# Reordering the weight slots of the up side in the fast FFN pairs, with matching accumulation flags

A Trainium2 kernel in raw Bass, reviewed for correctness before it was run.

## The reference

~~~python
import math
import jax, jax.numpy as jnp
from jax import lax
import numpy as np
D_MODEL = 2048
BATCH = 1
SEQ = 256
DEPTH = 1
DIFF_HEADS = 8
DIFF_HEAD_DIM = 64
DIFF_V_DIM = 2 * DIFF_HEAD_DIM
DIFF_WIDTH = DIFF_HEADS * DIFF_V_DIM
SWA_Q_HEADS = 16
SWA_KV_HEADS = 4
SWA_GROUP = SWA_Q_HEADS // SWA_KV_HEADS
SWA_HEAD_DIM = 64
SWA_WIDTH = SWA_Q_HEADS * SWA_HEAD_DIM
SWA_KV_WIDTH = SWA_KV_HEADS * SWA_HEAD_DIM
WINDOW = 128
Q_BLOCK = 128
D_FF = 5504
NORM_EPS = 1e-6
N_BRANCHES = 2
NEG_INF = -1e30
COL_SIZES = (DIFF_WIDTH, DIFF_WIDTH, DIFF_WIDTH, SWA_WIDTH, SWA_KV_WIDTH, SWA_KV_WIDTH, N_BRANCHES * D_MODEL)
IN_COLS = DIFF_WIDTH * 3 + SWA_WIDTH + 2 * SWA_KV_WIDTH + N_BRANCHES * D_MODEL
kernel_name = "hybrid_diffattn_swa_sink_gated_macaron"
def rmsnorm(x, g):
    xf = x.astype(jnp.float32)
    y = xf * lax.rsqrt(jnp.mean(xf * xf, axis=-1, keepdims=True) + NORM_EPS)
    return (y * g.astype(jnp.float32)).astype(x.dtype)
def alibi_slopes(n):
    return jnp.asarray(2.0 ** (-8.0 * np.arange(1, n + 1) / n), dtype=jnp.float32)
def swiglu(h, w_in, w_out):
    gu = h @ w_in
    g, u = jnp.split(gu, 2, axis=-1)
    return (jax.nn.silu(g) * u) @ w_out
def diff_attention(q, k, v, lam_params, subln, lam_init):
    B, S = q.shape[0], q.shape[1]
    nb = S // Q_BLOCK
    scale = DIFF_HEAD_DIM ** -0.5
    q = q.reshape(B, S, DIFF_HEADS, 2, DIFF_HEAD_DIM) * scale
    k = k.reshape(B, S, DIFF_HEADS, 2, DIFF_HEAD_DIM)
    v = v.reshape(B, S, DIFF_HEADS, DIFF_V_DIM)
    lp = lam_params.astype(jnp.float32)
    lam = jnp.exp(jnp.sum(lp[0] * lp[1])) - jnp.exp(jnp.sum(lp[2] * lp[3])) + lam_init
    slopes = alibi_slopes(DIFF_HEADS)
    k_pos = jnp.arange(S, dtype=jnp.int32)
    qb = jnp.moveaxis(q.reshape(B, nb, Q_BLOCK, DIFF_HEADS, 2, DIFF_HEAD_DIM), 1, 0)
    def body(args):
        qi, i = args
        s = jnp.einsum('bqhcd,bkhcd->bhcqk', qi, k).astype(jnp.float32)
        q_pos = i * Q_BLOCK + jnp.arange(Q_BLOCK, dtype=jnp.int32)
        dist_i = q_pos[:, None] - k_pos[None, :]
        dist = dist_i.astype(jnp.float32)
        bias = -slopes[:, None, None, None] * dist
        s = jnp.where(dist_i >= 0, s + bias, NEG_INF)
        p = jax.nn.softmax(s, axis=-1)
        a = p[:, :, 0] - lam * p[:, :, 1]
        return jnp.einsum('bhqk,bkhe->bqhe', a.astype(v.dtype), v)
    o = lax.map(body, (qb, jnp.arange(nb, dtype=jnp.int32)))
    o = jnp.moveaxis(o, 0, 1).reshape(B, S, DIFF_HEADS, DIFF_V_DIM)
    o = rmsnorm(o, subln) * (1.0 - lam_init)
    return o.reshape(B, S, DIFF_WIDTH)
def swa_attention(q, k, v, sinks):
    B, S = q.shape[0], q.shape[1]
    nb = S // Q_BLOCK
    scale = SWA_HEAD_DIM ** -0.5
    qb = (q * scale).reshape(B, nb, Q_BLOCK, SWA_KV_HEADS, SWA_GROUP, SWA_HEAD_DIM)
    kb = k.reshape(B, nb, Q_BLOCK, SWA_KV_HEADS, SWA_HEAD_DIM)
    vb = v.reshape(B, nb, Q_BLOCK, SWA_KV_HEADS, SWA_HEAD_DIM)
    pad = ((0, 0), (1, 0), (0, 0), (0, 0), (0, 0))
    kk = jnp.concatenate([jnp.pad(kb, pad)[:, :-1], kb], axis=2)
    vv = jnp.concatenate([jnp.pad(vb, pad)[:, :-1], vb], axis=2)
    s = jnp.einsum('bnqkgd,bnskd->bnkgqs', qb, kk).astype(jnp.float32)
    blk = jnp.arange(nb, dtype=jnp.int32)[:, None]
    q_pos = blk * Q_BLOCK + jnp.arange(Q_BLOCK, dtype=jnp.int32)[None, :]
    k_pos = blk * Q_BLOCK - Q_BLOCK + jnp.arange(2 * Q_BLOCK, dtype=jnp.int32)[None, :]
    dist_i = q_pos[:, :, None] - k_pos[:, None, :]
    mask = (dist_i >= 0) & (dist_i < WINDOW) & (k_pos[:, None, :] >= 0)
    slopes = alibi_slopes(SWA_Q_HEADS).reshape(SWA_KV_HEADS, SWA_GROUP)
    bias = -slopes[None, :, :, None, None] * dist_i.astype(jnp.float32)[:, None, None]
    s = jnp.where(mask[None, :, None, None], s + bias[None], NEG_INF)
    sink = jnp.broadcast_to(sinks.astype(jnp.float32).reshape(1, 1, SWA_KV_HEADS, SWA_GROUP, 1, 1),
                            s.shape[:-1] + (1,))
    p = jax.nn.softmax(jnp.concatenate([s, sink], axis=-1), axis=-1)[..., :-1]
    o = jnp.einsum('bnkgqs,bnskd->bnqkgd', p.astype(vv.dtype), vv)
    return o.reshape(B, S, SWA_WIDTH)
def setup_inputs(seed: int = 0) -> dict:
    key = jax.random.key(seed)
    ks = jax.random.split(key, 20)
    f32 = jnp.float32
    def w(k, shape, fan_in):
        return jax.random.normal(k, shape, f32) * (fan_in ** -0.5)
    def gain(k, dim):
        return 1.0 + 0.02 * jax.random.normal(k, (DEPTH, dim), f32)
    return {
        "x": jax.random.normal(ks[0], (BATCH, SEQ, D_MODEL), f32),
        "ffn1_norm_pre": gain(ks[1], D_MODEL),
        "ffn1_w_in": w(ks[2], (DEPTH, D_MODEL, 2 * D_FF), D_MODEL),
        "ffn1_w_out": w(ks[3], (DEPTH, D_FF, D_MODEL), D_FF),
        "ffn1_norm_post": gain(ks[4], D_MODEL),
        "mix_norm_pre": gain(ks[5], D_MODEL),
        "w_in": w(ks[6], (DEPTH, D_MODEL, IN_COLS), D_MODEL),
        "diff_lambda": 0.1 * jax.random.normal(ks[7], (DEPTH, 4, DIFF_HEAD_DIM), f32),
        "diff_subln": gain(ks[8], DIFF_V_DIM),
        "swa_sinks": 0.5 * jax.random.normal(ks[9], (DEPTH, SWA_Q_HEADS), f32),
        "w_branch_diff": w(ks[10], (DEPTH, DIFF_WIDTH, D_MODEL), DIFF_WIDTH),
        "w_branch_swa": w(ks[11], (DEPTH, SWA_WIDTH, D_MODEL), SWA_WIDTH),
        "w_out": w(ks[12], (DEPTH, D_MODEL, D_MODEL), D_MODEL),
        "mix_norm_post": gain(ks[13], D_MODEL),
        "ffn2_norm_pre": gain(ks[14], D_MODEL),
        "ffn2_w_in": w(ks[15], (DEPTH, D_MODEL, 2 * D_FF), D_MODEL),
        "ffn2_w_out": w(ks[16], (DEPTH, D_FF, D_MODEL), D_FF),
        "ffn2_norm_post": gain(ks[17], D_MODEL),
    }
def reference(x, ffn1_norm_pre, ffn1_w_in, ffn1_w_out, ffn1_norm_post, mix_norm_pre, w_in,
              diff_lambda, diff_subln, swa_sinks, w_branch_diff, w_branch_swa, w_out,
              mix_norm_post, ffn2_norm_pre, ffn2_w_in, ffn2_w_out, ffn2_norm_post):
    split_idx = []
    acc = 0
    for c in COL_SIZES[:-1]:
        acc += c
        split_idx.append(acc)
    for l in range(DEPTH):
        lam_init = 0.8 - 0.6 * math.exp(-0.3 * l)
        h = rmsnorm(x, ffn1_norm_pre[l])
        x = x + 0.5 * rmsnorm(swiglu(h, ffn1_w_in[l], ffn1_w_out[l]), ffn1_norm_post[l])
        h = rmsnorm(x, mix_norm_pre[l])
        proj = h @ w_in[l]
        dq, dk, dv, sq, sk, sv, gates = jnp.split(proj, split_idx, axis=-1)
        B, S = x.shape[0], x.shape[1]
        sk = sk.reshape(B, S, SWA_KV_HEADS, SWA_HEAD_DIM)
        sv = sv.reshape(B, S, SWA_KV_HEADS, SWA_HEAD_DIM)
        ya = diff_attention(dq, dk, dv, diff_lambda[l], diff_subln[l], lam_init) @ w_branch_diff[l]
        yb = swa_attention(sq, sk, sv, swa_sinks[l]) @ w_branch_swa[l]
        ga, gb = jnp.split(gates, 2, axis=-1)
        y = (jax.nn.sigmoid(ga) * ya + jax.nn.sigmoid(gb) * yb) @ w_out[l]
        x = x + rmsnorm(y, mix_norm_post[l])
        h = rmsnorm(x, ffn2_norm_pre[l])
        x = x + 0.5 * rmsnorm(swiglu(h, ffn2_w_in[l], ffn2_w_out[l]), ffn2_norm_post[l])
    return x
_drawn_inputs = setup_inputs
def setup_inputs(seed=0):
    import zlib
    import numpy as np
    out = dict(_drawn_inputs(seed))
    spreads = {}
    factors = {'ffn1_norm_pre': 3.036,
     'ffn1_norm_post': 4.606,
     'diff_subln': 11.218,
     'swa_sinks': 17.708,
     'mix_norm_post': 10.917,
     'ffn2_norm_pre': 18.579,
     'ffn2_norm_post': 117.278}
    for name, (base, spread) in spreads.items():
        noise = np.random.default_rng([zlib.crc32(name.encode()), seed]).standard_normal(out[name].shape)
        drawn = base * np.exp(spread * noise) if base else spread * noise
        out[name] = __import__('jax').numpy.asarray(drawn.astype(out[name].dtype))
    for name, factor in factors.items():
        out[name] = (out[name] * factor).astype(out[name].dtype)
    return out
~~~

## The kernel before

This version passed the check below.

Parts that the change does not touch are left out, as marked.

~~~python
from contextlib import ExitStack
import numpy as np
import concourse.bass as bass
from concourse import mybir
F32 = mybir.dt.float32
F32R = mybir.dt.float32r
BF16 = mybir.dt.bfloat16
ALU = mybir.AluOpType
ACT = mybir.ActivationFunctionType
AX = mybir.AxisListType
P = 128
CW = 512
D_MODEL, SEQ, D_FF = 2048, 256, 5504
MT = SEQ // P
KT = D_MODEL // P
FT = D_FF // P
HEADS, HD = 8, 64
SWA_HEADS, KV_HEADS = 16, 4
WIDTH = 1024
WINDOW = 128
EPS = 1e-6
LAM_INIT = 0.8 - 0.6 * 1.0
MASKED = 1e34
SUBS = 8
NG = D_MODEL // CW
PAIRS = D_FF // CW
TAIL = D_FF - PAIRS * CW
OUT_GROUPS = [3] * 5 + [4] * 7
assert sum(OUT_GROUPS) == FT
QKV_LOOPS, QKV_CHUNKS, GATE_CHUNKS = 3, 9, 8
UNITS = 16
LEAD = 3
FAST = 2
FAST_PAIRS = range(1, 9)
STD, CROSS, CORNER, SHARED = range(4)
def pair_slots(i):
    gate = [(STD, g) for g in range(4)]
    up = [(STD, 0), (STD, 1), (STD, 2), (STD, 3)]
    if i in FAST_PAIRS:
        gate = [(STD, 1), (CROSS, 0), (STD, 2), (STD, 3)]
        up = [(STD, 1), (CORNER, 0), (STD, 2), (STD, 3)]
    if i + 1 in FAST_PAIRS:
        up = up[:2] + [(SHARED, 0), up[2], (SHARED, 1), up[3]]
    return gate, up
GATE_AT, UP_AT, FFN_SUBS = [], [], []
for _i in range(PAIRS + 1):
    for _at, _slots in zip((GATE_AT, UP_AT), pair_slots(_i)):
        _at.append(len(FFN_SUBS))
        FFN_SUBS += [(_kind, _arg, _half) for _kind, _arg in _slots for _half in range(2)]
GATE_AT.append(len(FFN_SUBS))
assert len(FFN_SUBS) % 8 == 0
FFN8 = len(FFN_SUBS) // 8
def kind_of(r):
    return FFN_SUBS[r] if 0 <= r < len(FFN_SUBS) else (STD, 0, r % 2)
def sums_count(k, r):
    made = [kind == CROSS or (kind == SHARED and half == 0) for kind, arg, half in FFN_SUBS]
    return k * sum(made) + sum(made[:r + 1])
def fast_count(k, i):
    return len(FAST_PAIRS) * k + len([f for f in FAST_PAIRS if f < i])
A8 = 0
B8 = A8 + FFN8
C8 = B8 + NG * 3
G8 = C8 + QKV_CHUNKS
D8 = G8 + GATE_CHUNKS
E8 = D8 + NG
F8 = E8 + NG
H8 = F8 + FFN8
TOTAL_SUBS = 8 * (H8 + NG * 3)
PC_START = 0
PC_A = PC_START + 8
PC_BC = PC_A + 2 * (PAIRS + 1)
PC_QK = PC_BC + 8
PC_SK = PC_QK + 12
PC_O = PC_SK + 2
PC_D = PC_O + 8
PC_EF = PC_D + 2 * NG
PC_F = PC_EF + 8
NO_SPLIT = 14
PC_PRE, SKIP_PRE = [PC_START, PC_BC, PC_EF], [0, 0, NO_SPLIT]
SC_START, SC_BC, SC_O, SC_EF = 0, 8, 16, 20
U_B = PAIRS + 1
U_C = U_B + 2
U_G = [U_C + 5, U_C + 4]
U_D = [U_C + 9, U_C + 8]
U_E = [U_D[0] + NG, U_D[1] + NG]
U_F = [U_E[0] + 2, U_E[1] + 2]
U_H = [U_F[0] + PAIRS + 1, U_F[1] + PAIRS + 1]
R_PRE = [0, 2, 12]
R_POST = [1, 11, 13]
R_HEAD = 3
ROOTS = 14
ROOT_STEPS = [(n, m) for n in range(ROOTS) for m in ((0, 1) if n in R_POST else (None,))]
def root_count(n, m=None):
    return ROOT_STEPS.index((n, m)) + 1
SKEW = 4
PIECES = [(0, 0), (1, 0), (0, 1), (1, 1), (2, 0), (2, 1), (3, 0), (3, 1)]
UPDATES = [0, 1, 4, 6, 2, 3, 5, 7]
Q_X, Q_Y, Q_O = [0, 16, 48], [8, 40, 56], 24
FULL_SUBS = [[2 * j, 2 * j + 1] for j in range(SUBS)]
ATT_CHUNKS = GATE_CHUNKS + 1
SK_UNIT = 2
O_TURN = 8 * ATT_CHUNKS - 4
def chunk_hooks(hooks, g):
    return {j: (lambda fs=hooks[8 * g + j]: [f() for f in fs]) for j in range(8) if 8 * g + j in hooks}
def out_subs():
    subs, k = [], 0
    for n in OUT_GROUPS:
        subs += [list(range(k, k + 2)), list(range(k + 2, k + n))]
        k += n
    return subs
HIDDEN_SUBS = out_subs()
def head_slope(n, i):
    return float(2.0 ** (-8.0 * (i + 1) / n))
def layer_kernel(nc, x, ffn1_norm_pre, ffn1_w_in, ffn1_w_out, ffn1_norm_post, mix_norm_pre, w_in,
                 diff_lambda, diff_subln, swa_sinks, w_branch_diff, w_branch_swa, w_out,
                 mix_norm_post, ffn2_norm_pre, ffn2_w_in, ffn2_w_out, ffn2_norm_post, out):
    with ExitStack() as ctx:
        base = (nc.sbuf_base + 31) // 32 * 32
        place = [base]
        def region(words):
            at = place[0]
            place[0] += 4 * words
            return at
        def sb(name, shape, dt, at):
            return nc.alloc_sbuf_tensor_at(name, shape, dt, offset=at)
        HALF = KT * P
        r_x = region(MT * D_MODEL)
        r_h = region(4 * HALF)
        r_act = region(2 * FT * SEQ)
        r_raw = region(4 * 4 * CW)
        r_hi = region(4 * 2 * CW)
        r_lo = region(4 * 2 * CW)
        r_stage = region(MT * CW)
        xs = sb("xs", [P, MT, D_MODEL], F32, r_x)
        h_hi = [sb(f"h_hi{m}", [P, KT, P], F32R, r_h + 8 * m * HALF) for m in range(MT)]
        h_lo = [sb(f"h_lo{m}", [P, KT, P], F32R, r_h + 8 * m * HALF + 4 * HALF) for m in range(MT)]
        y = [sb(f"y{m}", [P, D_MODEL], F32, r_h + 8 * m * HALF) for m in range(MT)]
        gain = sb("gain", [P, D_MODEL], F32, r_h + 12 * HALF)
        a_hi = sb("a_hi", [P, FT, SEQ], F32R, r_act)
        a_lo = sb("a_lo", [P, FT, SEQ], F32R, r_act + 4 * FT * SEQ)
        at = r_act
        qk = sb("qk", [P, 24, SEQ], F32, at)
        skt = sb("skt", [P, KV_HEADS, SEQ], F32, at + 4 * 24 * SEQ)
        dv = sb("dv", [P, MT, WIDTH], F32, at + 4 * 28 * SEQ)
        sv = sb("sv", [P, MT, KV_HEADS * HD], F32, at + 4 * 36 * SEQ)
        gates = sb("gates", [P, MT, 2 * D_MODEL], F32, at + 4 * 38 * SEQ)
        sc = sb("sc", [P, 2, 2, 3 * P], F32, at + 4 * 70 * SEQ)
        pt = sb("pt", [P, 2, 2, 3 * P], F32, at + 4 * 76 * SEQ)
        assert 82 * SEQ <= 2 * FT * SEQ
        spare = 4 * (FAST_PAIRS[-1]) * SEQ
        at = r_act + 4 * spare
        comb_hi = sb("comb_hi", [P, 4, FAST, P], F32R, at)
        t2 = sb("t2", [P, FAST, CW], F32, at + 16 * FAST * P)
        rejoined = sb("rejoined", [P, MT, 2 * FAST, P], F32, at + 16 * FAST * P)
        assert 4 * FAST * P + FAST * CW <= FT * SEQ - spare
        at += 4 * FT * SEQ
        comb_lo = sb("comb_lo", [P, 4, FAST, P], F32R, at)
        comb = sb("comb", [P, 4, FAST, P], F32, at + 16 * FAST * P)
        gate_fix = sb("gate_fix", [P, MT, CW], F32, at + 16 * FAST * P)
        assert 4 * FAST * P + max(MT * CW, 4 * FAST * P) <= FT * SEQ - spare
        up_fix = [sb(f"up_fix{m}", [P, CW], F32, r_act + 4 * (spare + m * FT * SEQ) + 16 * FAST * P + 4 * MT * CW)
                  for m in range(MT)]
        assert 4 * FAST * P + (MT + 1) * CW <= FT * SEQ - spare
        at = r_act
        z_hi = sb("z_hi", [P, KT, SEQ], F32R, at)
        z_lo = sb("z_lo", [P, KT, SEQ], F32R, at + 4 * KT * SEQ)
        raw = sb("raw", [P, 4, 4, CW], F32, r_raw)
        w_hi = sb("w_hi", [P, 4, 2, CW], F32R, r_hi)
        w_lo = sb("w_lo", [P, 4, 2, CW], F32R, r_lo)
        stage = sb("stage", [P, MT, CW], F32, r_stage)
        ident = sb("ident", [P, P], F32, region(P))
        dist = sb("dist", [P, 2, 3 * P], F32, region(6 * P))
        junk = sb("junk", [P, CW], BF16, region(CW // 2))
# ... lines 174 to 182 left out
        nsink = sb("nsink", [P, SWA_HEADS], F32, region(16))
        half = sb("half", [P, 2], F32, region(8))
        ssum = sb("ssum", [P, 2], F32, region(8))
        ssq = sb("ssq", [P, MT, NG], F32, region(8))
# ... lines 187 to 198 left out
        ctx.enter_context(nc.sbuf_tensor("arena", [P, (place[0] - base) // 4], F32))
        acc = ctx.enter_context(nc.psum_tensor("acc", [P, 2, MT, CW], F32))
        tp = ctx.enter_context(nc.psum_tensor("tp", [P, 4, CW], F32))
        def sem(name):
            return ctx.enter_context(nc.semaphore(name))
# ... lines 204 to 261 left out
        out_d = out[0].rearrange("(m p) n -> p m n", p=P)
        block = ctx.enter_context(nc.Block())
        @block.sync
        def _(sp):
            def load(b8, j, w, row, tiles, col, width):
                if not (isinstance(b8, int) and 4 * b8 + j < 4):
                    sp.wait_ge(lo_ready, b8 * 8 + (2 * j - 6))
                src = w[row:row + tiles * P, bass.ds(col, width)].rearrange("(k p) n -> p k n", p=P)
                sp.dma_start(raw[:, j % 4, 0:tiles, 0:width], src).then_inc(raw_in[j % 4], 16)
            def chunk(b8, w, col, width=CW):
                for j in range(4):
                    load(b8, j, w, j * 4 * P, 4, col, width)
            def gate_up(b8, w, begun=False):
                def odd_tiles(j, col):
                    sp.wait_ge(lo_ready, 2 * j - 6)
# ... lines 277 to 284 left out
                for i in range(PAIRS + 1):
                    width = CW if i < PAIRS else TAIL
                    for side, first in enumerate((GATE_AT[i], UP_AT[i])):
                        if begun and i == side == 0:
                            continue
                        for j, (kind, arg) in enumerate(pair_slots(i)[side]):
                            j += 4 * b8 + first // 2
                            if kind == STD:
                                load(0, j, w, arg * 4 * P, 4, side * D_FF + i * CW, width)
                            elif kind == SHARED:
                                three_blocks(j, arg, i + 1)
                            else:
# ... lines 297 to 341 left out
            sp.wait_ge(x_new, before + NG)
            sp.dma_start(out_d[:, 0, :], xs[:, 0, :]).then_inc(out_written, 16)
            for q in range(NG):
                sp.wait_ge(x_new, before + NG + q + 1)
                sp.dma_start(out_d[:, 1, q * CW:(q + 1) * CW], xs[:, 1, q * CW:(q + 1) * CW]).then_inc(out_written, 16)
            sp.wait_ge(out_written, 16 * (1 + NG))
        @block.gpsimd
        def _(gp):
            steps = [0]
            def link(ins):
                steps[0] += 1
                ins.then_inc(gp_step, 1)
                gp.wait_ge(gp_step, steps[0])
            link(nc.gpsimd.memset(ident[:], 0.0))
            nc.gpsimd.affine_select(out=ident[:], in_=ident[:], compare_op=ALU.not_equal, fill=1.0, base=0,
                                    pattern=[[-1, P]], channel_multiplier=1).then_inc(consts_made, 1)
            nc.gpsimd.memset(half[:], -0.5).then_inc(consts_made, 1)
            for kind in range(2):
                nc.gpsimd.iota(dist[:, kind, 0:P], pattern=[[-1, P]], base=0, channel_multiplier=1,
                               allow_small_or_imprecise_dtypes=True)
                link(nc.gpsimd.iota(dist[:, kind, P:3 * P], pattern=[[-1, 2 * P]], base=P, channel_multiplier=1,
                                    allow_small_or_imprecise_dtypes=True))
                for lo, n, b in ((0, P, 0), (P, 2 * P, P)):
                    d = dist[:, kind, lo:lo + n]
                    link(nc.gpsimd.affine_select(out=d, in_=d, compare_op=ALU.is_ge, fill=MASKED, base=b,
                                                 pattern=[[-1, n]], channel_multiplier=1))
                    if kind:
                        link(nc.gpsimd.affine_select(out=d, in_=d, compare_op=ALU.is_ge, fill=MASKED,
                                                     base=WINDOW - 1 - b, pattern=[[1, n]],
                                                     channel_multiplier=-1))
            for i, (n, m) in enumerate(ROOT_STEPS):
                gp.wait_ge(var_ready, i + 1)
                if i == 0:
                    gp.wait_ge(consts_made, 2)
                ms = slice(0, MT) if m is None else slice(m, m + 1)
                nc.gpsimd.tensor_tensor(root[:, n, ms], var[:, n, ms], half[:, ms], ALU.pow).then_inc(root_ready, 1)
        @block.tensor
        def _(pe):
            def chunk(b8, par, lhs, subs, width=CW, before=None, at=0, skew=()):
                def products(j, m):
                    if before and (j, m) in before:
                        before[j, m]()
                    if m == 0:
                        if before and j in before:
                            before[j]()
                        pe.wait_ge(lo_ready, b8 * 8 + (at + j + 1))
                    for t, k in enumerate(subs[j]):
                        first = j == 0 and t == 0
                        last = j == len(subs) - 1 and t == len(subs[j]) - 1
                        s = (at + j) % 4
                        wh, wl = w_hi[:, s, t, 0:width], w_lo[:, s, t, 0:width]
                        xh, xl = lhs(k, m)
                        o = acc[:, par, m, 0:width]
                        nc.tensor.matmul(o, xh, wh, start=first, stop=False)
                        nc.tensor.matmul(o, xh, wl, start=False, stop=False)
                        mm = nc.tensor.matmul(o, xl, wh, start=False, stop=last)
                    if m == 1:
                        mm.then_inc(multiplied, 1)
                    elif j == len(subs) - 1 and j in skew and skew[0] > 0:
                        mm.then_inc(tile0_done, 1)
                order = [(j, m) for j in range(len(subs)) if j not in skew for m in range(MT)]
                run = [(j, m) for m in range(MT) for j in skew]
                if skew and skew[0] == 0:
                    order = run + order
                else:
                    order += run
                for j, m in order:
                    products(j, m)
            def from_h(k, m):
                return h_hi[m][:, k, :], h_lo[m][:, k, :]
            def from_a(k, m):
                return a_hi[:, k, m * P:(m + 1) * P], a_lo[:, k, m * P:(m + 1) * P]
            def from_z(k, m):
                return z_hi[:, k, m * P:(m + 1) * P], z_lo[:, k, m * P:(m + 1) * P]
            def turn(src, b, tiles):
                for t in range(tiles):
                    mm = nc.tensor.transpose(tp[:, b, t * P:(t + 1) * P], src(t), ident[:])
                mm.then_inc(turned, 1)
            def turn_stage(pieces, tiles=4):
                pe.wait_ge(piece_out, pieces)
                for m in range(MT):
                    turn(lambda t: stage[:, m, t * P:(t + 1) * P], m, tiles)
            def boundary(pc, ready, src):
                def piece(i):
                    q, m = PIECES[i]
                    ready(i)
                    if i >= 4:
                        pe.wait_ge(piece_out, pc + i - 3)
                    elif pc:
                        pe.wait_ge(piece_out, pc)
                    turn(lambda t: src(4 * q + t, m), bank(i), 4)
                def have(n):
                    pe.wait_ge(piece_out, pc + n)
                def first_two():
                    piece(0)
                    piece(1)
                if pc:
                    start = {(0, 0): lambda: have(1), (2, 0): lambda: have(2),
                             (3, 0): lambda: piece(2), (0, 1): lambda: (piece(3), have(3))}
                else:
                    start = {(0, 0): lambda: (piece(0), have(1)), (1, 0): lambda: piece(1),
                             (2, 0): lambda: (pe.wait_ge(cols_copied, 1), piece(2), piece(3), have(2)),
                             (0, 1): lambda: have(3)}
                return first_two, {
                        **start,
                        (1, 1): lambda: (piece(4), piece(5)), (2, 1): lambda: have(4),
                        (3, 1): lambda: (piece(6), piece(7)),
                        (4, 0): lambda: have(5), (4, 1): lambda: have(6),
                        (6, 0): lambda: have(7), (6, 1): lambda: have(8)}
            def x_tile(k, m):
                return xs[:, m, k * P:(k + 1) * P]
            def gate_up(b8, pc, uses, hooks):
                k = 0 if b8 == A8 else 1
                gate_bank = [acc[:, 0, m, :] for m in range(MT)]
                def turn_last(i):
                    if i - 1 in FAST_PAIRS:
                        pe.wait_ge(stage_ready, 2 * fast_count(k, i))
                    else:
                        pe.wait_ge(acc_free[1], 2 * (uses[1] + i))
                    turn_stage(pc + 2 * (i - 1))
                def block(o, x, s, t, width, first, last):
                    wh, wl = w_hi[:, s % 4, t, 0:width], w_lo[:, s % 4, t, 0:width]
                    nc.tensor.matmul(o[:, 0:width], x[0], wh, start=first, stop=False)
                    nc.tensor.matmul(o[:, 0:width], x[0], wl, start=False, stop=False)
                    return nc.tensor.matmul(o[:, 0:width], x[1], wh, start=False, stop=last)
                def from_comb(c, q):
                    return comb_hi[:, c, q, :], comb_lo[:, c, q, :]
                def side(i, at, slots, banks, shared_banks, before):
                    width = CW if i < PAIRS else TAIL
                    n = 2 * len(slots)
                    for j in range(n):
                        kind, arg, half = kind_of(at + j)
                        s = 8 * b8 + at + j
                        if j in before:
                            before[j]()
                        pe.wait_ge(lo_ready, s + 1)
                        if kind == STD:
                            for m in range(MT):
                                for t in range(2):
                                    mm = block(banks[m], from_h(4 * arg + 2 * half + t, m), s, t, width,
                                               j == t == 0, j == n - 1 and t == 1)
                        elif kind == CROSS:
                            for m in range(MT):
                                mm = block(banks[m], from_h(2 * half + 1, m), s, m, CW, False, False)
                        elif kind == CORNER:
                            mm = block(banks[0], from_comb(3, half), s, 0, CW, False, False)
                        elif half == 0:
                            block(gate_bank[0], from_h(2 * arg, 0), s, 0, CW, arg == 0, arg == FAST - 1)
                            mm = block(shared_banks[0], from_comb(0, arg), s, 1, CW, arg == 0, arg == FAST - 1)
                        else:
                            block(gate_bank[1], from_comb(2, arg), s, 0, CW, arg == 0, arg == FAST - 1)
                            mm = block(shared_banks[1], from_comb(1, arg), s, 1, CW, arg == 0, arg == FAST - 1)
                        mm.then_inc(multiplied, 1)
                def begin_shared(i):
                    pe.wait_ge(acc_free[0], 2 * (uses[0] + i + 1))
                    if i == 0:
                        pe.wait_ge(comb_ready, k + 1)
                        pe.wait_ge(cols_copied, 2)
                    if uses[1] + i > 0:
                        pe.wait_ge(acc_free[1], 2 * (uses[1] + i))
                if uses[0] > 0:
                    pe.wait_ge(acc_free[0], 2 * uses[0])
                chunk(b8, 0, from_h, FULL_SUBS, CW, hooks, skew=range(SKEW))
                for i in range(PAIRS + 1):
                    gate, up = pair_slots(i)
                    if i:
                        if i in FAST_PAIRS:
                            pe.wait_ge(shared_copied, 2 * fast_count(k, i + 1))
                        else:
                            pe.wait_ge(acc_free[0], 2 * (uses[0] + i))
                        side(i, GATE_AT[i], gate, gate_bank, None, {2: lambda: turn_last(i)})
                    if i in FAST_PAIRS:
                        pe.wait_ge(shared_read, fast_count(k, i + 1))
                    elif uses[1] + i > 0:
                        pe.wait_ge(acc_free[1], 2 * (uses[1] + i))
                    begun = up.index((SHARED, 0)) if (SHARED, 0) in up else None
                    side(i, UP_AT[i], up, up_banks(i), up_banks(i + 1),
                         {2 * begun: lambda: begin_shared(i)} if begun else {})
            def turn_tail(pc, uses):
                def hook():
                    pe.wait_ge(acc_free[1], 2 * (uses[1] + PAIRS + 1))
                    turn_stage(pc + 2 * PAIRS, TAIL // P)
                return hook
            def down(b8, uses, lhs, subs, pieces, turn_last=None, turn_first=None):
                def two(t, hook):
                    for par in range(2):
                        pe.wait_ge(acc_free[par], 2 * (uses[par] + t))
                        late = {len(subs) - (3 if len(subs) > 8 else 2): lambda: pe.wait_ge(piece_out, pieces)}
                        if hook and par == 0:
                            late[2] = hook
                        if turn_first and par and t:
                            late[len(subs) - 2, 1] = turn_first
                        chunk(b8 + (2 * t + par) * (len(subs) // 8), par, lhs, subs, before=late,
                              skew=range(len(subs) - SKEW, len(subs)) if par and t else ())
                two(0, turn_last)
                two(1, None)
            def turn_rows(group, n, b):
                nc.tensor.transpose(tp[:, b, 0:n], rows[0:n, group, :], ident[0:n, 0:n]).then_inc(cols_turned, 1)
            def turn_late_rows():
                pe.wait_ge(late_rows_in, 16 * 3)
                turn_rows(1, 2 * KT + 1, 2)
            pe.wait_ge(rows_in, 16)
            pe.wait_ge(consts_made, 1)
            turn_rows(0, KT, 1)
            hooks = boundary(PC_START, lambda i: pe.wait_ge(x_in[PIECES[i][0]], 16), x_tile)[1]
            hooks[7] = turn_late_rows
            gate_up(A8, PC_A, [0, 0], hooks)
            def updated(k):
                def ready(i):
                    pe.wait_ge(x_new, len(UPDATES) * k + UPDATES.index(i) + 1)
                return ready
            turn_first, hooks = boundary(PC_BC, updated(0), x_tile)
            down(B8, [U_B, U_B], from_a, HIDDEN_SUBS, PC_BC, turn_tail(PC_A, [0, 0]), turn_first)
            def turn_qk(c, par, i):
                def hook():
                    pe.wait_ge(acc_free[par], 2 * (U_C + i + 1))
                    turn_stage(PC_QK + 2 * c)
                return hook
            def qk_pair(i, first_hooks):
                for par in range(2):
                    pe.wait_ge(acc_free[par], 2 * (U_C + i))
                    chunk(C8 + 2 * i + par, par, from_h, FULL_SUBS,
                          before={2: turn_qk(2 * i, 0, i)} if par else first_hooks,
                          skew=range(SKEW) if isinstance(i, int) and i + par == 0 else ())
            qk_pair(0, hooks)
            with pe.Fori(1, QKV_LOOPS) as i:
                qk_pair(i, {2: turn_qk(2 * i - 1, 1, i - 1)})
            for c in range(6, QKV_CHUNKS - 1):
                pe.wait_ge(acc_free[c % 2], 2 * (U_C + c // 2))
                chunk(C8 + c, c % 2, from_h, FULL_SUBS, before={2: turn_qk(5, 1, 2)} if c == 6 else None)
            def scores(u):
                qt = u if u < HEADS else 16 + u - HEADS
                if u:
                    pe.wait_ge(score_read, u)
                if u in (0, SK_UNIT + 1):
                    pe.wait_ge(piece_out, PC_SK if u == 0 else PC_O)
                for m in range(MT):
                    for c in range(2):
                        r = slice(c * HD, (c + 1) * HD)
                        kt = qk[r, HEADS + u, :] if u < HEADS else skt[r, (u - HEADS) // 2, :]
                        mm = nc.tensor.matmul(tp[:, 2 + c, m * P:P + 2 * m * P], qk[r, qt, m * P:(m + 1) * P],
                                              kt[:, 0:(m + 1) * P], start=True, stop=True)
                mm.then_inc(scored, 1)
            def turn_p(u):
                pe.wait_ge(mixed, u + 1)
                if u:
                    pe.wait_ge(o_read, u)
                for c in range(1 if u < HEADS else 2):
                    for b in range(3):
                        mm = nc.tensor.transpose(tp[:, c, b * P:(b + 1) * P], sc[:, u % 2, c, b * P:(b + 1) * P],
                                                 ident[:])
                mm.then_inc(p_turned, 1)
            def pv(u):
                pe.wait_ge(p_copied, u + 1)
                if u == 0:
                    pe.wait_ge(acc_free[1], 2 * (U_C + 4))
                for c in range(1 if u < HEADS else 2):
                    n = P if u < HEADS else HD
                    for m in range(MT):
                        o = tp[:, m, 3 * P + c * HD:3 * P + c * HD + n]
                        for k in range(m + 1):
                            v = dv[:, k, u * P:(u + 1) * P] if u < HEADS else \
                                sv[:, k, (u - HEADS) // 2 * HD:(u - HEADS) // 2 * HD + HD]
                            b = m + k
                            mm = nc.tensor.matmul(o, pt[:, u % 2, c, b * P:(b + 1) * P], v,
                                                  start=(k == 0), stop=(k == m))
                mm.then_inc(pv_done, 1)
            hooks = {}
            for u in range(UNITS):
                hooks.setdefault(4 * u, []).append(lambda u=u: scores(u))
            for u in range(UNITS):
                hooks.setdefault(4 * u + 4, []).append(lambda u=u: turn_p(u))
                hooks.setdefault(4 * u + 6, []).append(lambda u=u: pv(u))
            def turn_sk():
                pe.wait_ge(acc_free[0], 2 * (U_C + QKV_CHUNKS // 2 + 1))
                pe.wait_ge(score_read, SK_UNIT + 1)
# ... lines 618 to 641 left out
            def branch(n, first, second, skew=()):
                for par, hk in ((0, first), (1, second)):
                    if not (skew and par == 0):
                        pe.wait_ge(acc_free[par], 2 * (U_D[par] + n))
                    chunk(D8 + n, par, from_h, FULL_SUBS[4 * par:4 * par + 4], before=hk, at=4 * par,
# ... lines 647 to 662 left out
            down(H8, U_H, from_a, HIDDEN_SUBS, PC_F + 2 * (PAIRS + 1), turn_tail(PC_F, U_F))
        @block.scalar
        def _(act):
            def split(b8, j):
                s = j + LEAD
                if isinstance(b8, int) and 8 * b8 + s >= TOTAL_SUBS:
                    return
                g = s // 2
                if s % 2 == 0:
                    act.wait_ge(raw_in[g % 4], b8 * 16 + 16 * (g // 4 + 1))
                elif isinstance(b8, int) and 8 * b8 + s in (1, 3):
                    act.wait_ge(odd_in[g], 16)
                if not (isinstance(b8, int) and 8 * b8 + s < 4):
                    act.wait_ge(multiplied, b8 * 8 + (s - 3))
                nc.scalar.activation(w_hi[:, s % 4], raw[:, g % 4, s % 2 * 2:s % 2 * 2 + 2], ACT.Copy)\
                    .then_inc(hi_ready, 1)
            def steps(b8, n, before=None):
                for j in range(n):
                    if before and j in before:
                        before[j]()
                    split(b8, j)
            def ffn_split(b8, k, p):
                s = 8 * b8 + p + LEAD
                g = s // 2
                kind, arg, half = kind_of(p + LEAD)
                if s % 2 == 0:
                    act.wait_ge(raw_in[g % 4], 16 * (g // 4 + 1))
                if kind in (CROSS, SHARED):
                    act.wait_ge(sums_ready, sums_count(k, p + LEAD))
                if kind == SHARED and half == 1:
                    nc.scalar.activation(t2[:, arg, :], raw[:, g % 4, 3, :], ACT.Copy)
                act.wait_ge(multiplied, s - 3)
                n = 1 if kind == CORNER else 2
                nc.scalar.activation(w_hi[:, s % 4, 0:n], raw[:, g % 4, s % 2 * 2:s % 2 * 2 + n], ACT.Copy)\
                    .then_inc(hi_ready, 1)
# ... lines 698 to 719 left out
            def square(n, src, total):
                if not (isinstance(n, int) and n == 0):
                    act.wait_ge(squared, n)
                nc.scalar.activation(junk[:, 0:src.shape[-1]], src, ACT.Square, accum_out=total)\
# ... lines 724 to 732 left out
            def gate_up(b8, pc, uses, k, hooks):
# ... lines 734 to 744 left out
                for i in range(PAIRS + 1):
# ... lines 746 to 753 left out
                    for m in range(MT):
# ... lines 755 to 758 left out
                        else:
                            nc.scalar.activation(stage[:, m, 0:width], acc[:, 0, m, 0:width], ACT.Silu,
                                                 scale=root[:, R_PRE[k], m:m + 1]).then_inc(acc_free[0], 1)
                    up = pair_slots(i)[1]
                    before = {}
                    if (SHARED, FAST - 1) in up:
                        done = 2 * up.index((SHARED, FAST - 1)) + 2
                        before[done] = lambda: copy_shared(i, done)
                    ffn_steps(b8, f, UP_AT[i], GATE_AT[i + 1] - UP_AT[i], before)
# ... lines 768 to 808 left out
            def qk_pair(i, hooks):
                for par in range(2):
                    steps(C8 + 2 * i + par, 8, None if par else hooks)
                    if isinstance(i, int) and i == 0 and par == 0:
                        act.wait_ge(root_ready, root_count(R_PRE[1]))
                    to_stage(par, 2 * i + par)
# ... lines 815 to 867 left out
            KW = KV_HEADS * HD
# ... lines 869 to 906 left out
            down(H8, 3, 2, ffn2_norm_post, None, tail_hi(PC_F))
        @block.vector
        def _(dve):
            chain = [0]
# ... lines 911 to 914 left out
            def split(b8, j):
                s = j + LEAD
                if isinstance(b8, int) and 8 * b8 + s >= TOTAL_SUBS:
                    return
                g = s // 2
# ... lines 920 to 922 left out
            def steps(b8, n, before=None):
                for j in range(n):
                    if before and j in before:
                        before[j]()
                    split(b8, j)
            def block_sums(b8, k, r):
                kind, arg, half = kind_of(r)
                g = (8 * b8 + r) // 2
                v = raw[:, g % 4]
                if kind == CROSS:
                    if half == 0:
                        dve.wait_ge(raw_in[g % 4], 16 * (g // 4 + 1))
                    nc.vector.tensor_tensor(v[:, 2 * half + 1, :], v[:, 2 * half, :], t2[:, half, :],
                                            ALU.add).then_inc(sums_ready, 1)
                elif kind == SHARED and half == 0:
                    uses = [i for i in FAST_PAIRS if UP_AT[i - 1] < r]
                    dve.wait_ge(raw_in[g % 4], 16 * (g // 4 + 1))
# ... lines 940 to 943 left out
            def ffn_split(b8, k, p):
                s = 8 * b8 + p + LEAD
                g = s // 2
                block_sums(b8, k, p + LEAD + 1)
                n = 1 if kind_of(p + LEAD)[0] == CORNER else 2
                dve.wait_ge(hi_ready, s + 1)
                nc.vector.tensor_tensor(w_lo[:, s % 4, 0:n], raw[:, g % 4, s % 2 * 2:s % 2 * 2 + n],
# ... lines 951 to 1167 left out
            def scores_read(u):
# ... lines 1169 to 1184 left out
                for m in range(MT):
                    ins = nc.vector.tensor_reduce(nmax[:, b, m, :], sc[:, b, :, m * P:P + 2 * m * P], AX.X,
                                                  ALU.max, negate=True)
                if u >= HEADS:
                    link(ins)
# ... lines 1190 to 1264 left out
            def gate_sum(n):
                if not (isinstance(n, int) and n == 0):
                    dve.wait_ge(turned, PC_D + 2 * n)
                dve.wait_ge(acc_free[1], 2 * (U_D[1] + 1 + n))
# ... lines 1269 to 1287 left out
_INS = ["x", "ffn1_norm_pre", "ffn1_w_in", "ffn1_w_out", "ffn1_norm_post", "mix_norm_pre", "w_in",
        "diff_lambda", "diff_subln", "swa_sinks", "w_branch_diff", "w_branch_swa", "w_out",
        "mix_norm_post", "ffn2_norm_pre", "ffn2_w_in", "ffn2_w_out", "ffn2_norm_post"]
def kernel(**inputs):
    import concourse.bacc as bacc
    from concourse.bass_utils import run_bass_kernel_spmd
    nc = bacc.Bacc("TRN2", target_bir_lowering=False, num_devices=1)
    arrays, args = {}, []
    for name in _INS:
        a = np.ascontiguousarray(inputs[name])
        arrays[f"in_{name}"] = a
        args.append(nc.dram_tensor(f"in_{name}", a.shape, mybir.dt.from_np(a.dtype), kind="ExternalInput").ap())
    out = nc.dram_tensor("out_0", (1, SEQ, D_MODEL), F32, kind="ExternalOutput").ap()
# ... lines 1301 to 1304 left out
~~~

## The change

In the fast pairs the FFN replaces part of the gate and up products by a seven-product block scheme. Its SHARED products are accumulated during the previous pair's up side. The change issues the SHARED slots one slot earlier and moves the short CORNER slot to the end of the up side, so that ScalarE and VectorE have more time to evacuate the shared sums before the next gate side starts. `side` now closes the two row tiles' accumulation groups separately: tile 0 closes on the corner product, tile 1 on the last standard slot.

~~~diff
--- before.py
+++ after.py
@@ -37,11 +37,11 @@
     gate = [(STD, g) for g in range(4)]
     up = [(STD, 0), (STD, 1), (STD, 2), (STD, 3)]
     if i in FAST_PAIRS:
         gate = [(STD, 1), (CROSS, 0), (STD, 2), (STD, 3)]
-        up = [(STD, 1), (CORNER, 0), (STD, 2), (STD, 3)]
+        up = [(STD, 1), (STD, 2), (STD, 3), (CORNER, 0)]
     if i + 1 in FAST_PAIRS:
-        up = up[:2] + [(SHARED, 0), up[2], (SHARED, 1), up[3]]
+        up = up[:1] + [(SHARED, 0), up[1], (SHARED, 1)] + up[2:]
     return gate, up
 GATE_AT, UP_AT, FFN_SUBS = [], [], []
 for _i in range(PAIRS + 1):
     for _at, _slots in zip((GATE_AT, UP_AT), pair_slots(_i)):
@@ -468,8 +468,10 @@
                     return comb_hi[:, c, q, :], comb_lo[:, c, q, :]
                 def side(i, at, slots, banks, shared_banks, before):
                     width = CW if i < PAIRS else TAIL
                     n = 2 * len(slots)
+                    last_std = max(j for j in range(n) if slots[j // 2][0] == STD)
+                    last_of = [n - 1, last_std]
                     for j in range(n):
                         kind, arg, half = kind_of(at + j)
                         s = 8 * b8 + at + j
                         if j in before:
@@ -478,14 +480,14 @@
                         if kind == STD:
                             for m in range(MT):
                                 for t in range(2):
                                     mm = block(banks[m], from_h(4 * arg + 2 * half + t, m), s, t, width,
-                                               j == t == 0, j == n - 1 and t == 1)
+                                               j == t == 0, j in (last_std, n - 1) and t == 1 and j >= last_of[m])
                         elif kind == CROSS:
                             for m in range(MT):
                                 mm = block(banks[m], from_h(2 * half + 1, m), s, m, CW, False, False)
                         elif kind == CORNER:
-                            mm = block(banks[0], from_comb(3, half), s, 0, CW, False, False)
+                            mm = block(banks[0], from_comb(3, half), s, 0, CW, False, j == n - 1)
                         elif half == 0:
                             block(gate_bank[0], from_h(2 * arg, 0), s, 0, CW, arg == 0, arg == FAST - 1)
                             mm = block(shared_banks[0], from_comb(0, arg), s, 1, CW, arg == 0, arg == FAST - 1)
                         else:
~~~

## The check

The check is the build for the chip, then a run in the instruction-level simulator with its race detector on. The run must end, and the outputs must be finite and agree with the reference within bounds. The ways it can end:

A. it passes
B. a data race: two accesses to the same memory (SBUF, PSUM or DRAM) that nothing orders, a PSUM bank conflict among them
C. a semaphore race: a wait that different increments can meet, or an increment or clear that is not ordered with a wait and can change what the wait sees
D. deadlock or hang: instructions wait on each other for ever, whether the build finds the cycle, the simulator stops, or the run times out
E. NaN or inf turns up in an output or on the way
F. wrong values: finite, but they differ from the reference by more than the check allows
G. a read of memory that was never written or still holds another tile's data, or an access out of bounds
H. the build refuses the kernel: no space, an operand or instruction that the hardware rules do not allow, or a check of the builder such as low-precision accumulation
I. the chip stops the program with an error

## The review, before the run

**New layout.** Pair 0's up side is now STD0, SHARED0, STD1, SHARED1, STD2, STD3. Pairs 1 to 7 have STD1, SHARED0, STD2, SHARED1, STD3, CORNER, and pair 8 ends in CORNER. The sub count is unchanged, so `FFN8` and the semaphore bases hold.

**Accumulation flags, safe.** With CORNER last in a 12-sub side, `last_std` is 9 and `n - 1` is 11. Bank 1 stops at j=9, t=1, and bank 0 stops on CORNER half 1. On gate sides and standard up sides `last_std == n - 1`, so both banks stop there as before. `j == t == 0` still starts both banks.

**PSUM reuse, safe.** The hook moves to j=2. `begin_shared` still waits for gate i's read through `acc_free[0]` and up i-1's read through `acc_free[1]`. In pair 0 ScalarE issues Silu i before its up steps, after it has split subs through `UP_AT[i]+2`, so there this wait alone closes no cycle. `copy_shared` moves from step 10 to step 8 of 12, when splits through `UP_AT+10` are issued.

**comb lifetime, safe.** `comb_hi` and `comb_lo` alias pair 8's part of `a_hi` and `a_lo`. That part is written only after `turn_last(9)`, which follows up 8's CORNER in PE order and waits on `stage_ready`.

**t2 between pairs, safe.** ScalarE waits `sums_ready` up to the SHARED sub. That count includes the earlier CROSS sums that read `t2`.

**Start of the pipeline, the doubtful place.** Splits run `LEAD = 3` subs ahead, and VectorE's `block_sums(b8, k, p + LEAD + 1)` runs 4 ahead. `UP_AT[0]` is 8.
- Before, the first SHARED sub was 12. Its sum was made at p=8, the first step of up 0, and its split ran at p=9. Every gate 0 step (p=0..7) handled only STD subs.
- After, the first SHARED sub is 10. Its sum must be made at p=6 and its split runs at p=7. Both now fall inside gate 0.

Which routine runs gate 0 is not shown, but ScalarE gives strong evidence. Sub 3 of the first FFN needs `act.wait_ge(odd_in[g], 16)`. That wait exists only in the plain `split`, under `in (1, 3)`, and `ffn_split` has none. With a lead of 3, sub 3 is gate 0's step 0. Gate 0 therefore most likely goes through plain `steps`, which knows nothing of slot kinds. PE likewise runs gate 0 through plain `chunk`.

If VectorE does the same, nobody calls `block_sums` for r=10:
1. At p=7, ScalarE's plain split copies sub 10 without waiting for its sum, and VectorE makes its lo part.
2. At p=8, ScalarE's `ffn_split` reaches sub 11, SHARED half 1, and waits `sums_ready >= sums_count(0, 11) = 1`.
3. At p=8, VectorE calls `block_sums` for r=12, now STD, which makes nothing. It then waits `hi_ready >= 12`, which is ScalarE's split of sub 11.
4. The next sum is r=14, made at VectorE's p=10, which is never reached.

ScalarE and VectorE wait on each other. PE stops for want of lo 11, and SP stops behind `lo_ready`.

**If gate 0 is kind-aware after all.** `rejoined` shares bytes with `t2`. ScalarE's first `t2` copy moves from p=10 to p=8, gated by a VectorE sum that moves from p=8 to p=6. If the combinations are formed between those steps, the copy races their reads of `rejoined`. If only VectorE were kind-aware, ScalarE's split of sub 10 would race the in-place sum. `comb_ready` and `cols_copied` are also needed two subs earlier, at sub 10.

**Numerics, safe.** Only the order of fp32 accumulation changes.

Least trust: the hand-over from gate 0's steps to up 0's steps, which relied on the first SHARED sub being at least 4 past `UP_AT[0]`.

A 0.19, B 0.14, C 0.01, D 0.60, E 0.01, F 0.03, G 0.01, H 0.01, I 0.00

Forecast: D.

## The result

The version deadlocked.

~~~text
DeadlockException: Deadlock detected!
simulate(): machine quiescent with 56 timeline(s) still parked — deadlock:
  core 0 I-1058: parked on SemWait { wait: SyncWait { sync_type: semaphore, id: 129, ant_name: Some("var_ready"), wait_mode: sem_ge_imm, wait_value: Some(2), wait_reg: None }, receive_overhead_ns: 35 }
  core 0 I-1060: parked on DeviceAcquire { device: Engine { engine: Pool, component: WAIT_STAGE }, role: OTHER, parts: DeviceParts { mask: 65535, mode: 0 } }
  core 0 I-1062: parked on DeviceAcquire { device: Engine { engine: Pool, component: WAIT_STAGE }, role: OTHER, parts: DeviceParts { mask: 65535, mode: 0 } }
  core 0 I-1064: parked on DeviceAcquire { device: Engine { engine: Pool, component: WAIT_STAGE }, role: OTHER, parts: DeviceParts { mask: 65535, mode: 0 } }
  core 0 I-1066: parked on DeviceAcquire { device: Engine { engine: Pool, component: WAIT_STAGE }, role: OTHER, parts: DeviceParts { mask: 65535, mode: 0 } }
  core 0 I-1068: parked on DeviceAcquire { device: Engine { engine: Pool, component: WAIT_STAGE }, role: OTHER, parts: DeviceParts { mask: 65535, mode: 0 } }
  core 0 I-1070: parked on DeviceAcquire { device: Engine { engine: Pool, component: WAIT_STAGE }, role: OTHER, parts: DeviceParts { mask: 65535, mode: 0 } }
  core 0 I-1072: parked on DeviceAcquire { device: Engine { engine: Pool, component: WAIT_STAGE }, role: OTHER, parts: DeviceParts { mask: 65535, mode: 0 } }
  core 0 I-1074: parked on DeviceAcquire { device: Engine { engine: Pool, component: WAIT_STAGE }, role: OTHER, parts: DeviceParts { mask: 65535, mode: 0 } }
  core 0 I-1082: parked on DeviceAcquire { device: Engine { engine: Pool, component: ISSUE_QUEUE }, role: OTHER, parts: DeviceParts { mask: 65535, mode: 0 } }
  core 0 I-11154: parked on SemWait { wait: SyncWait { sync_type: semaphore, id: 150, ant_name: Some("sums_ready"), wait_mode: sem_ge_imm, wait_value: Some(1), wait_reg: None }, receive_overhead_ns: 8 }
  core 0 I-11156: parked on DeviceAcquire { device: Engine { engine: Activation, component: WAIT_STAGE }, role: OTHER, parts: DeviceParts { mask: 65535, mode: 0 } }
  core 0 I-11158: parked on DeviceAcquire { device: Engine { engine: Activation, component: WAIT_STAGE }, role: OTHER, parts: DeviceParts { mask: 65535, mode: 0 } }
  core 0 I-1290: parked on DeviceAcquire { device: Engine { engine: PE, component: WAIT_STAGE }, role: OTHER, parts: DeviceParts { mask: 65535, mode: 0 } }
  core 0 I-1290: parked on SemWait { wait: SyncWait { sync_type: semaphore, id: 118, ant_name: Some
~~~

## The repair

A later version passed the same check. Against the failing version:

~~~diff
--- before.py
+++ after.py
@@ -34,19 +34,20 @@
 FAST_PAIRS = range(1, 9)
 STD, CROSS, CORNER, SHARED = range(4)
 def pair_slots(i):
     gate = [(STD, g) for g in range(4)]
     up = [(STD, 0), (STD, 1), (STD, 2), (STD, 3)]
     if i in FAST_PAIRS:
         gate = [(STD, 1), (CROSS, 0), (STD, 2), (STD, 3)]
         up = [(STD, 1), (STD, 2), (STD, 3), (CORNER, 0)]
     if i + 1 in FAST_PAIRS:
-        up = up[:1] + [(SHARED, 0), up[1], (SHARED, 1)] + up[2:]
+        up = up[:1] + [(SHARED, 0), up[1], (SHARED, 1)] + up[2:] if i else \
+            up[:2] + [(SHARED, 0), up[2], (SHARED, 1), up[3]]
     return gate, up
 GATE_AT, UP_AT, FFN_SUBS = [], [], []
 for _i in range(PAIRS + 1):
     for _at, _slots in zip((GATE_AT, UP_AT), pair_slots(_i)):
         _at.append(len(FFN_SUBS))
         FFN_SUBS += [(_kind, _arg, _half) for _kind, _arg in _slots for _half in range(2)]
 GATE_AT.append(len(FFN_SUBS))
 assert len(FFN_SUBS) % 8 == 0
 FFN8 = len(FFN_SUBS) // 8
~~~

## Why

**Cause.** The fault is in the slot order of pair 0, in this line:

`up = up[:1] + [(SHARED, 0), up[1], (SHARED, 1)] + up[2:]`

`UP_AT[0]` is 8. Pair 0's up side becomes STD0 (subs 8, 9), SHARED0 (10, 11), STD1 (12, 13), SHARED1 (14, 15), STD2 and STD3. Before the change, SHARED0 was subs 12 and 13.

**When the sum must be made.** VectorE makes a block's sum one step ahead of its split, with `block_sums(b8, k, p + LEAD + 1)` and `LEAD = 3`. The sum for sub r is therefore due at step r - 4.
- For r = 12 this is step 8, the first step of up 0.
- For r = 10 it is step 6, inside gate 0.

Gate 0 appears to run through the plain `split`, which makes no sums in the lines printed. In the code printed, the sub 3 wait `act.wait_ge(odd_in[g], 16)` stands only in ScalarE's plain `split`, and PE runs gate 0 through plain `chunk`. The sum for sub 10 is then skipped.

**The wait in the message.** ScalarE is parked on `sums_ready` with `wait_value: Some(1)`. `sums_count` gives 1 for r = 10 to 13 with k = 0. Of those, only subs 10 and 11 are SHARED and so reach the wait. With k = 1 every count is at least 32, so this is the first FFN.

**Code order, on that reading.**
1. The missing producer comes first: VectorE's sum for r = 10, due at step 6 and never issued.
2. At step 7 ScalarE splits sub 10 without waiting for its sum, and VectorE makes its lo part. `hi_ready` stands at 11.
3. At step 8 ScalarE's `ffn_split` takes sub 11 and waits for `sums_ready` to reach 1, ahead of its own `hi_ready` increment.
4. At step 8 VectorE calls `block_sums` for r = 12, which is STD, so no sum is made. It then runs `dve.wait_ge(hi_ready, s + 1)`, a wait for 12. That increment stands behind ScalarE's parked wait.
5. VectorE's next sum is r = 14, at step 10, which it cannot reach.

ScalarE waits for a sum that VectorE could issue only later, and VectorE waits for ScalarE's split. Pool, parked on `var_ready` at 2, is downstream: it needs the first FFN's post-norm variance.

**Repair.** The branch on `if i else up[:2] + [(SHARED, 0), up[2], (SHARED, 1), up[3]]` gives pair 0 its old order back. The first SHARED sub is 12 again, and its sum falls on step 8. This cures the fault, since the producer is issued ahead of the wait; no wait was loosened.

Pairs 1 to 7 keep the early SHARED slots. There the sum for SHARED0 falls two steps before the up side, inside the pair's gate side, and the sum for SHARED1 falls in the up side. The passing run shows that those gate sides make the sum. The move of CORNER to the end, `last_std` and `last_of` are untouched by the repair, and the passing run shows they had no part in the hang.

**Not settled.** VectorE's gate 0 code and its parked instruction do not appear, and PE's semaphore name is cut off (id 118). The message fits sub 10 as well as sub 11; the `odd_in` wait favours 11. A kind-aware gate 0 blocked by some other wait is not strictly excluded. The repair would restore that timing too.

## On a chip

Yes: the missing `sums_ready` increment is a matter of which instructions are in the engine programs, so ScalarE would wait for ever on a chip too, and the run would end in a timeout. This rests on the code and on the Trainium skill's page "Debugging Trainium Hangs", which counts an unsatisfiable set of semaphore waits among the causes of kernel hangs; it was not run on a chip.

## The review in hindsight

The forecast was right. The deciding step was turning slot positions into step numbers: "After, the first SHARED sub is 10. Its sum must be made at p=6 and its split runs at p=7. Both now fall inside gate 0." It then asked which routine runs gate 0 and inferred it, as most likely, from the `in (1, 3)` wait, which in the printed code only the plain `split` has.

The chain it predicted, `sums_ready >= 1` at sub 11 with VectorE held on `hi_ready >= 12`, agrees with the one wait value the tool prints for ScalarE. Its "Least trust" line gives the distance the repair restores: "relied on the first SHARED sub being at least 4 past `UP_AT[0]`".

No real flaw stands out. The flag lines it closed as safe are unchanged in the version that passed, and the slot order behind its PSUM and comb arguments is kept there for pairs 1 to 8; pair 0 went back to its old order.

## What to carry to other kernels

When a work table is reordered in a kernel whose engines run several entries ahead, subtract each engine's lead from the new position and see which loop, and which routine, now handles that entry. Do this first for the first trip, which often runs through a simpler prologue than the rest. A special entry that slides into a prologue blind to its kind can lose its producer, while a later routine still waits for it.
